# A change to a kernel

A Trainium2 kernel in raw Bass for eight cores. Each change is traced through the code before it is run; then its result is given, and at the end why.

## The inputs

From the reference program:

~~~python
D_MODEL = 2048
BATCH = 2
SEQ = 4096
DEPTH = 1
GLA_HEADS = 4
GLA_DK = D_MODEL // (2 * GLA_HEADS)
GLA_DV = D_MODEL // GLA_HEADS
GLA_RANK = 16
GLA_TAU = 16.0
GLA_CHUNK = 64
FOX_HEADS = 8
FOX_DH = 128
FOX_BLOCK = 128
D_FF = 5632
CONV_W = 3
PLE_DIM = 256
LN_EPS = 1e-5
RMS_EPS = 1e-6
ALPHA = (2 * DEPTH) ** 0.25
BETA = (8 * DEPTH) ** -0.25
GLA_QK = GLA_HEADS * GLA_DK
GLA_V = GLA_HEADS * GLA_DV
FOX_W = FOX_HEADS * FOX_DH
SPLITS = (GLA_QK, GLA_QK, GLA_V, GLA_V, GLA_RANK,
          FOX_W, FOX_W, FOX_W, FOX_HEADS,
          D_MODEL, D_MODEL)
N_IN = sum(SPLITS)
def setup_inputs(seed: int = 0) -> dict:
    key = jax.random.key(seed)
    ks = jax.random.split(key, 24)
    f32 = jnp.float32
    def nrm(k, shape, scale):
        return jax.random.normal(k, shape, f32) * scale
    L = DEPTH
    return {
        "x": nrm(ks[0], (BATCH, SEQ, D_MODEL), 1.0),
        "p": nrm(ks[1], (DEPTH, BATCH, SEQ, PLE_DIM), 1.0),
        "w_in": nrm(ks[2], (L, D_MODEL, N_IN), D_MODEL ** -0.5),
        "w_gla_lr": nrm(ks[3], (L, GLA_RANK, GLA_QK), GLA_RANK ** -0.5),
        "b_gla_lr": nrm(ks[4], (L, GLA_QK), 0.1),
        "gla_norm_g": 1.0 + nrm(ks[5], (L, GLA_DV), 0.02),
        "b_forget": jax.random.uniform(ks[6], (L, FOX_HEADS), f32, 1.0, 5.0),
        "w_branch_gla": nrm(ks[7], (L, GLA_V, D_MODEL), GLA_V ** -0.5),
        "w_branch_fox": nrm(ks[8], (L, FOX_W, D_MODEL), FOX_W ** -0.5),
        "w_out": nrm(ks[9], (L, D_MODEL, D_MODEL), BETA * D_MODEL ** -0.5),
        "ln1_g": 1.0 + nrm(ks[10], (L, D_MODEL), 0.02),
        "ln1_b": nrm(ks[11], (L, D_MODEL), 0.02),
        "w_gate": nrm(ks[12], (L, D_MODEL, D_FF), D_MODEL ** -0.5),
        "w_up": nrm(ks[13], (L, D_MODEL, D_FF), D_MODEL ** -0.5),
        "conv_w": nrm(ks[14], (L, CONV_W, D_FF), CONV_W ** -0.5),
        "conv_b": nrm(ks[15], (L, D_FF), 0.02),
        "w_down": nrm(ks[16], (L, D_FF, D_MODEL), BETA * D_FF ** -0.5),
        "ln2_g": 1.0 + nrm(ks[17], (L, D_MODEL), 0.02),
        "ln2_b": nrm(ks[18], (L, D_MODEL), 0.02),
        "w_ple_gate": nrm(ks[19], (L, D_MODEL, D_MODEL), D_MODEL ** -0.5),
        "w_ple_proj": nrm(ks[20], (L, PLE_DIM, D_MODEL), BETA * PLE_DIM ** -0.5),
    }
~~~

## The kernel

This version passes the check below. Parts that the changes do not touch are left out, as marked.

~~~python
import numpy as np
import concourse.bass as bass
import concourse.mybir as mybir
from concourse.bass_utils import run_bass_kernel_spmd
F32 = mybir.dt.float32
BF16 = mybir.dt.bfloat16
AF = mybir.ActivationFunctionType
ALU = mybir.AluOpType
D = 2048
S_LEN = 4096
NWIN = 4098
NOWN = 1026
HALO = 2
NREAL = 1024
OWN0 = NWIN - NOWN
NPRE = OWN0 // 128
QB = 114
NQ = NOWN // QB
NBLK = NPRE + NQ
# ... lines 20 to 24 left out
SCL = 128.0 ** -0.5
# ... lines 26 to 30 left out
def blk(b):
    return (b * 128, 128) if b < NPRE else (OWN0 + (b - NPRE) * QB, QB)
# ... lines 33 to 45 left out
    def up(self, name, *key, by=1):
        s = self.get(name)
        self.now[name] += by
        self.value[name, key] = self.now[name]
        return s, by
    def on(self, name, *key):
        return self.get(name), self.counted.get((name, key), 1)
# ... lines 53 to 58 left out
class Ring:
    def __init__(self, banks):
        self.banks, self.n, self.freed = banks, 0, {}
    def take(self):
        bank = self.banks[self.n % len(self.banks)]
        self.n += 1
        return bank, self.freed.pop(bank, None)
    def freed_by(self, bank, *signal):
        self.freed[bank] = signal
def emit(nc, F):
    def din(name, shape, dt=F32):
        return nc.dram_tensor(name, list(shape), dt, kind="ExternalInput").ap()
# ... lines 71 to 104 left out
    yT = nc.dram_tensor("yT", [D, NREAL], F32, kind="ExternalOutput").ap()
# ... lines 106 to 112 left out
    def sb(shape, dt, at=None):
        n = 1
        for s_ in shape[1:]:
            n *= s_
        nbytes = n * (2 if dt == BF16 else 4)
        off = (top[0] if at is None else at) + 31
        off = off // 32 * 32
        assert off + nbytes <= NA_BYTES, (off, nbytes)
        top[0] = off + nbytes
        v = arena[0:shape[0], off // 4:(off + nbytes) // 4]
        if dt == BF16:
            v = v.bitcast(BF16)
        if len(shape) == 3:
            v = v.rearrange("p (a b) -> p a b", a=shape[1])
# ... lines 127 to 133 stand in the diff
    trib = sb([128, 128], BF16)
    ones = sb([128, 128], F32)
    reset_own = sb([128, NOWN], F32)
    kmask = sb([128, NBLK], F32)
# ... lines 138 to 144 left out
    ln1g, ln1b, ln2g, ln2b = (sb([128, DC], F32) for _ in range(4))
# ... lines 146 to 149 left out
    ones33 = sb([128, NBLK], F32)
    assert top[0] <= 12288
    C0, C1, CEPS_LN, CEPS_RMS = (cst[:, i:i + 1] for i in range(4))
    OFF_XT = 12288
    OFF_OFT = OFF_XT + 32832
    OFF_OGT = OFF_OFT + 16416
    OFF_LOCAL = OFF_OGT + 32832
    XT = sb([128, DC, NOWN], BF16, at=OFF_XT)
    OFT = sb([128, 8, NOWN], BF16, at=OFF_OFT)
# ... lines 159 to 161 left out
    KT = sb([128, 4, NWIN], BF16, at=OFF_OGT)
    VA = sb([128, NBLK, 4, 130], BF16)
    QT = sb([128, 4, NOWN], BF16)
    LF = sb([128, NBLK, 8], F32)
    CK = sb([128, NBLK, 8], F32)
# ... lines 167 to 177 stand in the diff
    KH = sb([128, NPRE, 1024], BF16, at=OFF_LOCAL)
    XK = [sb([128, NPRE, 256], BF16) for _ in range(2)] + [sb([128, NPRE, 256], BF16, at=OFF_OGT + 12288 * k) for k in range(2)]
    OFF_MT = NA_BYTES - DC * 1024 * 2
    MT = sb([128, DC, 1024], BF16, at=OFF_MT)
    GLRP = [sb([32, 512], BF16, at=OFF_MT), sb([32, 512], BF16)]
    LP = [sb([128, 512], F32) for _ in range(2)]
    KHF = [sb([128, 512], BF16) for _ in range(2)]
    CP = [sb([128, 513], F32) for _ in range(8)]
# ... lines 186 to 219 left out
    SACC = [sb([128, 342], F32) for _ in range(2)]
    QACC = [sb([128, 342], F32) for _ in range(2)]
    SQ1 = [sb([128, 342], F32) for _ in range(2)]
# ... lines 223 to 232 left out
    WP4 = [sb([128, 2816], BF16) for _ in range(4)]
    SACC2 = sb([128, NREAL], F32)
    QACC2 = sb([128, NREAL], F32)
    SQ2 = [sb([128, 512], F32) for _ in range(2)]
# ... lines 237 to 239 left out
    YO = [sb([128, 512], F32) for _ in range(4)]
    SGT = [sb([128, 512], F32) for _ in range(2)]
    WPP = sb([128, DC, 256], BF16, at=OFF_GE)
# ... lines 243 to 260 stand in the diff
    gla_panels, panel_end = [], {}
    for h in range(4):
        for what in ("k", "q", "v0", "v1", "r0", "r1"):
            gla_panels.append((what, h))
# ... lines 265 to 269 left out
    for grp in range(2):
# ... lines 271 to 287 left out
    def pe_program(pe):
        ring = Ring([0, 1, 2, 3, 4])
        acc = Ring([5, 6])
        def project(key, frees, out_cols, free, w, act, kc, ready=lambda dc: None):
            bank, busy = ring.take()
# ... lines 293 to 299 left out
            ring.freed_by(bank, *frees)
        barrier(pe, "pe", 0)
        for hp in range(2):
            for ti, (t0, n) in enumerate(FOX_TILES):
                X = XTF[ti % 2]
                def x_ready(dc):
                    if dc % 4 == 0:
# ... lines 307 to 312 stand in the diff
                if ti == 0:
                    pe.wait_ge(*F.on("wv_in", hp))
                for tb, b in enumerate(tile_blks(t0, n)):
                    r0, rows = blk(b)[0] - t0, blk(b)[1]
                    project(("v", hp, ti, tb), ("out_v_dve" if tb % 2 else "out_v_act", hp, ti, tb), rows, 512, lambda dc: X[:, dc, r0:r0 + rows],
                            lambda dc: WPF[1][:, dc, :], DC)
                if hp == 0:
                    for tb, b in enumerate(tile_blks(t0, n)):
                        r0, rows = blk(b)[0] - t0, blk(b)[1]
                        if ti == 0 and tb == 0:
                            pe.wait_ge(*F.on("wff_in"))
                        project(("ff", hp, ti, tb), ("out_ff", ti, tb), rows, 8, lambda dc: X[:, dc, r0:r0 + rows],
                                lambda dc: WFF[:, dc, :], DC)
                if t0 >= OWN0:
                    if t0 == OWN0:
# ... lines 328 to 331 left out
            if hp == 0:
                LFf = LF.rearrange("p b h -> p (b h)")
                pe.wait_ge(*F.on("lf", NBLK - 1))
                for k, m in enumerate((tri, ones)):
                    bank, busy = ring.take()
# ... lines 337 to 339 left out
                    pe.matmul(ps[bank][:, 0:NBLK * 8], lhsT=m, rhs=LFf, start=True, stop=True).then_inc(*F.up("grp", "cum", k))
                    ring.freed_by(bank, "out_cum", k)
            pe.wait_ge(*F.on("out_k_act", hp, 8, 2))
            pe.wait_ge(*F.on("out_k_dve", hp, 8, 3))
            pe.wait_ge(*F.on("out_v_act", hp, 8, 2))
            pe.wait_ge(*F.on("out_v_dve", hp, 8, 1))
# ... lines 346 to 391 stand in the diff
        for ai, (a, n) in enumerate(ttiles(NOWN)):
            project(("glr", ai), ("out_glr", ai), 16, n, lambda dc: WG16[:, dc, :], lambda dc: XT[:, dc, a:a + n], DC,
                    (lambda dc: pe.wait_ge(*F.on("xt_in%d" % (dc // 4)))) if ai == 0 else lambda dc: None)
        for h in range(4):
            for kc in range(2):
                col = h * 256 + kc * 128
                for ai, (a, n) in enumerate(ttiles(NOWN)):
                    bank, busy = ring.take()
# ... lines 400 to 406 left out
                    ring.freed_by(bank, "out_z", h, kc, ai)
# ... lines 408 to 415 left out
                for tb in range(NQ):
                    bank, busy = ring.take()
# ... lines 418 to 441 left out
            for tb in range(NQ):
# ... lines 443 to 454 left out
                po, busy = acc.take()
# ... lines 456 to 509 left out
        for grp in range(2):
# ... lines 511 to 542 left out
    def pe_prefix(pe):
        small, big, turned = Ring([0, 1]), Ring([2, 3, 4, 5]), Ring([6, 7])
        pe.wait_ge(*F.on("wg16_in"))
        lag = 3
# ... lines 547 to 590 left out
        ring = Ring(list(range(8)))
# ... lines 592 to 606 left out
    def pe_sums(pe, ring, which, ai, sums, squares, q_by):
        for what, src, by in (("s", sums, "ln_dve"), ("q", squares, q_by)):
# ... lines 609 to 612 left out
            pe.wait_ge(*F.on(by, what + "acc", which, ai, DC - 1))
            n = 342 if which == 1 else 512
            pe.matmul(ps[bank][:, 0:n], lhsT=ones, rhs=src, start=True, stop=True).then_inc(*F.up("grp", "ln", which, what, ai))
            ring.freed_by(bank, "ln_dve", "mu" if what == "s" else "var", which, ai)
    def act_program(act):
        barrier(act, "act", 0)
        for hp in range(2):
            for ti, (t0, n) in enumerate(FOX_TILES):
                for h in (0, 2):
                    act.wait_ge(*F.on("grp", "k", hp, ti, h))
                    act.copy(out=KT[:, h, t0:t0 + n], in_=ps[bank_of["k", hp, ti, h]][:, 0:n]).then_inc(*F.up("out_k_act", hp, ti, h))
                for tb, b in list(enumerate(tile_blks(t0, n)))[::2]:
                    rows = blk(b)[1]
                    act.wait_ge(*F.on("grp", "v", hp, ti, tb))
                    act.copy(out=VA[0:rows, b, :, 0:128],
                             in_=ps[bank_of["v", hp, ti, tb]][0:rows, 0:512].rearrange("p (h d) -> p h d", h=4)).then_inc(
                                 *F.up("out_v_act", hp, ti, tb))
                if hp == 0:
                    for tb, b in enumerate(tile_blks(t0, n)):
                        rows = blk(b)[1]
                        act.wait_ge(*F.on("out_ff", ti, tb))
                        act.wait_ge(*F.on("lf0"))
                        act.activation(out=t8[0:rows], in_=t8[0:rows], func=AF.Exp, scale=-1.0, bias=C0[0:rows]).then_inc(*F.up("t8e", ti, tb))
                        act.wait_ge(*F.on("t8e", ti, tb))
                        act.activation(out=LF[0:rows, b, :], in_=t8[0:rows], func=AF.Ln, scale=1.0, bias=C1[0:rows]).then_inc(*F.up("lf", b))
                if t0 >= OWN0:
                    for h in (0, 2):
# ... lines 640 to 662 stand in the diff
            act.wait_ge(*F.on("grp", "glr", ai))
            if ai == 0:
                act.wait_ge(*F.on("glr0"))
            act.copy(out=GLR[0:16, a:a + n], in_=ps[bank_of["glr", ai]][0:16, 0:n]).then_inc(*F.up("out_glr", ai))
        B3 = Bb.rearrange("p (b t) -> p b t", t=QB)
        for h in range(4):
            for kc in range(2):
                for ai, (a, n) in enumerate(ttiles(NOWN)):
# ... lines 671 to 673 left out
                    act.activation(out=Lb[:, a:a + n], in_=ps[bank_of["z", h, kc, ai]][:, 0:n], func=AF.Exp, scale=-1.0,
                                   bias=nblr[:, h * 2 + kc:h * 2 + kc + 1]).then_inc(*F.up("out_z", h, kc, ai))
                act.wait_ge(*F.on("out_z", h, kc, 2))
                act.activation(out=Lb, in_=Lb, func=AF.Ln, scale=1.0, bias=C1).then_inc(*F.up("lsp", h, kc))
                act.wait_ge(*F.on("dcum", h, kc))
                act.activation(out=Db, in_=Db, func=AF.Exp, scale=1.0 / 16, bias=C0).then_inc(*F.up("dexp", h, kc))
                if kc == 0 and h:
                    act.wait_ge(*F.on("state", h - 1, NQ - 2, 1))
                act.activation(out=EBL[:, kc, 0:NQ], in_=B3[:, :, QB - 1], func=AF.Exp, scale=-1.0 / 16, bias=C0).then_inc(*F.up("ebl", h, kc))
                act.activation(out=EN, in_=Bb, func=AF.Exp, scale=1.0 / 16, bias=C0).then_inc(*F.up("en", h, kc))
                act.activation(out=EP, in_=Bb, func=AF.Exp, scale=-1.0 / 16, bias=C0).then_inc(*F.up("ep", h, kc))
                for tb in range(1, NQ, 2):
                    act.wait_ge(*F.on("grp", "kt", h, kc, tb))
                    act.copy(out=KHt[0:QB, tb, kc * 128:(kc + 1) * 128], in_=ps[bank_of["kt", h, kc, tb]][0:QB, 0:64].bitcast(BF16)).then_inc(
# ... lines 688 to 695 left out
            for vc in range(4):
                for ai, (a, n) in enumerate(ttiles(NOWN)):
                    act.wait_ge(*F.on("grp", "gr", h, vc, ai))
                    act.activation(out=SG[:, vc, a:a + n], in_=ps[bank_of["gr", h, vc, ai]][:, 0:n], func=AF.Silu, scale=1.0,
                                   bias=C0).then_inc(*F.up("out_gr", h, vc, ai))
# ... lines 701 to 704 left out
            for tb in range(NQ):
                act.wait_ge(*F.on("go", h, tb))
                for vc in range(4):
# ... lines 708 to 713 left out
                    act.activation(out=SQ, in_=ps[bank_of["go", h, tb]][:, vc * QB:(vc + 1) * QB], func=AF.Square, scale=1.0,
                                   bias=C0).then_inc(*F.up("gsq", h, tb, vc))
# ... lines 716 to 726 left out
        for dch in range(DC):
            for ai, (a, n) in enumerate(ttiles(NOWN)):
                prev = (dch, ai - 1) if ai else (dch - 1, 2)
# ... lines 730 to 756 left out
        for grp in range(2):
# ... lines 758 to 780 left out
        for k, (dch, ai) in enumerate(ple_order):
# ... lines 782 to 787 left out
            act.activation(out=R2[:, dch, ai * 512:ai * 512 + 512], in_=R2[:, dch, ai * 512:ai * 512 + 512], func=AF.Identity,
                           scale=ln2g[:, dch:dch + 1], bias=ln2b[:, dch:dch + 1]).then_inc(*F.up("ln_act", "x2f", k))
# ... lines 790 to 795 left out
    def act_prefix(act):
        for i in range(len(steps) + 1):
# ... lines 798 to 810 left out
            if i >= 1:
                k = i - 1
                act.wait_ge(*F.on("pre_dve", "pcum", k))
                act.activation(out=LP[k % 2], in_=CP[steps[k][1]][:, 0:512], func=AF.Exp, scale=-1.0 / 16, bias=C0).then_inc(*F.up("pre_act", "pdec", k))
        for xc in range(NXC):
            for k in (1, 3):
                act.wait_ge(*F.on("pre_pe", "pm", xc, k))
                act.copy(out=MT[:, xc * 2 + k // 2, 512:1024], in_=ps[bank_of["m", xc, k]]).then_inc(*F.up("pre_act", "mt_act", xc, k))
    def act_rstd(act, which, ai, RS):
        act.wait_ge(*F.on("ln_dve", "var", which, ai))
        act.activation(out=RS, in_=RS, func=AF.Ln, scale=1.0, bias=CEPS_LN).then_inc(*F.up("ln_act", "lnvar", which, ai))
        act.wait_ge(*F.on("ln_act", "lnvar", which, ai))
        act.activation(out=RS, in_=RS, func=AF.Exp, scale=-0.5, bias=C0).then_inc(*F.up("ln_act", "rstd", which, ai))
    def act_affine1(act, ai, dch):
        a, n = ttiles(NOWN)[ai]
        act.wait_ge(*F.on("ln_dve", "xn", 1, ai, dch))
        act.activation(out=X1b[:, dch, a:a + n], in_=R1[:, dch, a:a + n], func=AF.Identity, scale=ln1g[:, dch:dch + 1],
                       bias=ln1b[:, dch:dch + 1]).then_inc(*F.up("ln_act", "x1", ai, dch))
    def act_affine2(act, ai, dch):
        act.wait_ge(*F.on("ln_dve", "xn", 2, ai, dch))
        act.activation(out=X2b[:, dch, HALO + ai * 512:HALO + ai * 512 + 512], in_=R2[:, dch, ai * 512:ai * 512 + 512], func=AF.Identity,
                       scale=ln2g[:, dch:dch + 1], bias=ln2b[:, dch:dch + 1]).then_inc(*F.up("ln_act", "x2", ai, dch))
    def dve_program(dve):
# ... lines 834 to 836 left out
        for i, v in enumerate((0.0, 1.0, 1e-5, 1e-6)):
            dve.memset(cst[:, i:i + 1], v)
        dve.wait_ge(*F.on("consts_sp"))
# ... lines 840 to 847 stand in the diff
                    dve.wait_ge(*F.on("grp", "k", hp, ti, h))
                    dve.tensor_copy(out=KT[:, h, t0:t0 + n], in_=ps[bank_of["k", hp, ti, h]][:, 0:n]).then_inc(*F.up("out_k_dve", hp, ti, h))
                for tb, b in list(enumerate(tile_blks(t0, n)))[1::2]:
                    rows = blk(b)[1]
                    dve.wait_ge(*F.on("grp", "v", hp, ti, tb))
                    dve.tensor_copy(out=VA[0:rows, b, :, 0:128],
                                    in_=ps[bank_of["v", hp, ti, tb]][0:rows, 0:512].rearrange("p (h d) -> p h d", h=4)).then_inc(
                                        *F.up("out_v_dve", hp, ti, tb))
                if hp == 0:
                    for tb, b in enumerate(tile_blks(t0, n)):
                        rows = blk(b)[1]
# ... lines 859 to 861 left out
                        dve.tensor_tensor(out=t8[0:rows], in0=ps[bank_of["ff", hp, ti, tb]][0:rows, 0:8], in1=bfor[0:rows], op=ALU.add).then_inc(
                            *F.up("out_ff", ti, tb))
                if t0 >= OWN0:
                    for h in (1, 3):
                        dve.wait_ge(*F.on("grp", "q", hp, ti, h))
                        dve.tensor_copy(out=QT[:, h, t0 - OWN0:t0 - OWN0 + n], in_=ps[bank_of["q", hp, ti, h]][:, 0:n]).then_inc(
                            *F.up("out_q_dve", hp, ti, h))
            if hp == 0:
                dve.wait_ge(*F.on("grp", "cum", 1))
                dve.tensor_copy(out=TOT.rearrange("p b h -> p (b h)"), in_=ps[bank_of["cum", 1]][:, 0:NBLK * 8]).then_inc(*F.up("out_cum", 1))
                dve.wait_ge(*F.on("out_cum", 1))
                for h in range(8):
                    m = dve.tensor_tensor_scan(out=INC[:, :, h], data0=ones33, data1=TOT[:, :, h], initial=0.0, op0=ALU.mult, op1=ALU.add)
                m.then_inc(*F.up("inc"))
                dve.wait_ge(*F.on("inc"))
                dve.tensor_tensor(out=CK, in0=INC, in1=TOT, op=ALU.subtract).then_inc(*F.up("ck", 0))
                dve.wait_ge(*F.on("ck", 0))
                dve.tensor_tensor(out=CK.rearrange("p b h -> p (b h)"), in0=CK.rearrange("p b h -> p (b h)"),
                                  in1=ps[bank_of["cum", 0]][:, 0:NBLK * 8], op=ALU.add).then_inc(*F.up("out_cum", 0))
# ... lines 881 to 929 stand in the diff
        B3 = Bb.rearrange("p (b t) -> p b t", t=QB)
        for h in range(4):
            for kc in range(2):
# ... lines 933 to 935 left out
                dve.tensor_tensor_scan(out=Bb, data0=reset_own, data1=Lb, initial=0.0, op0=ALU.mult, op1=ALU.add).then_inc(*F.up("bcum", h, kc))
                dve.wait_ge(*F.on("bcum", h, kc))
                dve.tensor_tensor(out=Db.rearrange("p (b t) -> p b t", t=QB), in0=B3, in1=B3[:, :, QB - 1:QB].broadcast_to([128, NQ, QB]),
                                  op=ALU.subtract).then_inc(*F.up("dcum", h, kc))
                for ai, (a, n) in enumerate(ttiles(NOWN)):
                    dve.wait_ge(*F.on("grp", "gk", h, kc, ai))
                    dve.wait_ge(*F.on("dexp", h, kc))
                    if ai == 0 and h:
                        dve.wait_ge(*F.on("grp", "kt", h - 1, kc, NQ - 1))
                    pk = ps[bank_of["gk", h, kc, ai]]
                    dve.tensor_tensor(out=KHT[:, kc, a:a + n], in0=pk[:, 0:n], in1=Db[:, a:a + n], op=ALU.mult).then_inc(*F.up("khat", h, kc, ai))
                    dve.wait_ge(*F.on("en", h, kc))
                    if ai == 0 and kc == 0 and h:
                        dve.wait_ge(*F.on("go", h - 1, NQ - 1))
                    dve.tensor_tensor(out=KNT[:, kc, a:a + n], in0=pk[:, 0:n], in1=EN[:, a:a + n], op=ALU.mult).then_inc(*F.up("knot", h, kc, ai))
                    dve.wait_ge(*F.on("grp", "gq", h, kc, ai))
                    dve.wait_ge(*F.on("ep", h, kc))
                    dve.scalar_tensor_tensor(out=QPT[:, kc, a:a + n], in0=ps[bank_of["gq", h, kc, ai]][:, 0:n], scalar=256.0 ** -0.5,
                                             in1=EP[:, a:a + n], op0=ALU.mult, op1=ALU.mult).then_inc(*F.up("qhat", h, kc, ai))
                for tb in range(0, NQ, 2):
# ... lines 956 to 969 left out
            for tb in range(NQ):
# ... lines 971 to 977 left out
                po = ps[bank_of["go", h, tb]]
# ... lines 979 to 1045 left out
        for grp in range(2):
# ... lines 1047 to 1076 left out
                    dve.tensor_tensor(out=HB[:, fl, a:a + n], in0=ps[bank_of["up", grp, fl, ai]][:, 0:n], in1=GE[:, a:a + n], op=ALU.mult).then_inc(
                        *F.up("out_up", grp, fl, ai))
# ... lines 1079 to 1121 left out
    def dve_prefix(dve):
# ... lines 1123 to 1126 left out
        for i in range(len(steps) + 4):
            if i < len(steps):
# ... lines 1129 to 1137 left out
                dve.tensor_tensor_scan(out=CP[c][:, 1:513], data0=C1.broadcast_to([128, 512]), data1=LP[i % 2], initial=CP[c][:, 0:1],
                                       op0=ALU.mult, op1=ALU.add).then_inc(*F.up("pre_dve", "pcum", i))
            if 1 <= i <= len(steps):
# ... lines 1141 to 1145 left out
                dve.tensor_tensor(out=KHF[k % 2], in0=ps[bank_of["pk", k]], in1=LP[k % 2], op=ALU.mult).then_inc(*F.up("pre_dve", "khf", k))
# ... lines 1147 to 1149 left out
                dve.wait_ge(*F.on("pre_pe", "pt", k))
                dve.tensor_copy(out=KH[:, t * 4:t * 4 + 4, c * 128:c * 128 + 128],
                                in_=ps[bank_of["pt", k]][:, 0:256].bitcast(BF16).rearrange("p (b f) -> p b f", b=4)).then_inc(*F.up("pre_dve", "kh", k))
        for xc in range(NXC):
# ... lines 1154 to 1159 stand in the diff
            dve.wait_ge(*F.on("ln_dve", "xn", which, ai - 1, DC - 1))
        dve.tensor_scalar(out=MU[:, 0:n], in0=ps[bank_of["ln", which, "s", ai]][:, 0:n], scalar1=1.0 / D, scalar2=None, op0=ALU.mult).then_inc(
            *F.up("ln_dve", "mu", which, ai))
        dve.wait_ge(*F.on("ln_dve", "mu", which, ai))
        dve.tensor_tensor(out=RS[:, 0:n], in0=MU[:, 0:n], in1=MU[:, 0:n], op=ALU.mult).then_inc(*F.up("ln_dve", "mu2", which, ai))
        dve.wait_ge(*F.on("ln_dve", "mu2", which, ai))
        dve.wait_ge(*F.on("grp", "ln", which, "q", ai))
        dve.scalar_tensor_tensor(out=RS[:, 0:n], in0=ps[bank_of["ln", which, "q", ai]][:, 0:n], scalar=1.0 / D, in1=RS[:, 0:n],
                                 op0=ALU.mult, op1=ALU.subtract).then_inc(*F.up("ln_dve", "var", which, ai))
        dve.wait_ge(*F.on("ln_act", "rstd", which, ai))
    def dve_apply(dve, which, ai, dch, r, MU, RS):
        n = 342 if which == 1 else 512
        dve.wait_ge(*F.on("ln_act", "sq", which, ai, dch))
        dve.tensor_tensor(out=r, in0=r, in1=MU[:, 0:n], op=ALU.subtract).then_inc(*F.up("ln_dve", "xd", which, ai, dch))
        dve.wait_ge(*F.on("ln_dve", "xd", which, ai, dch))
        dve.tensor_tensor(out=r, in0=r, in1=RS[:, 0:n], op=ALU.mult).then_inc(*F.up("ln_dve", "xn", which, ai, dch))
    def pool_program(pool):
        pool.dma_start(out=ident[:], in_=ident_d).then_inc(*F.up("consts_pool", 0, by=16))
        pool.dma_start(out=trib[:], in_=tri_d).then_inc(*F.up("consts_pool", 1, by=16))
# ... lines 1179 to 1183 left out
        for hp in range(2):
# ... lines 1185 to 1283 left out
    for program, engine in for_engines:
# ... lines 1285 to 1292 left out
def kernel(x, p, w_in, w_gla_lr, b_gla_lr, gla_norm_g, b_forget, w_branch_gla, w_branch_fox, w_out,
# ... lines 1294 to 1334 left out
    for c in range(8):
# ... lines 1336 to 1343 left out
        for i in range(NBLK):
            t0, n = blk(i)
# ... lines 1346 to 1348 left out
        back = xw[:OWN0][::-1]
# ... lines 1350 to 1363 left out
~~~

## The check

Each version is built for the chip and then run in the instruction-level simulator with its race detector on. The run must end, and the outputs must be finite and agree with the reference within bounds. A version can fail by a data race, a semaphore race, a deadlock, NaN or inf, wrong values, a read of memory that it has not written, or a refusal by the build. The simulator fills memory that was never written with NaN and refuses most reads of bytes that still belong to an earlier tile.

## Change 1, to the kernel above

~~~diff
--- before.py
+++ after.py
@@ -127,7 +127,9 @@
         elif len(shape) == 4:
             v = v.rearrange("p (a b c) -> p a b c", a=shape[1], b=shape[2])
         return v
-    ps = [nc.alloc_psum_tensor("ps%d" % i, [128, 512], F32)[:, :] for i in range(8)]
+    psum = nc.alloc_psum_tensor("psum", [128, 8 * 512], F32)[:, :]
+    ps = [psum[:, 512 * i:512 * i + 512] for i in range(8)]
+    pairs = [psum[:, 1024 * i:1024 * i + 1024].rearrange("p (a n) -> p a n", a=2) for i in range(2)]
     bank_of = {}
     ident = sb([128, 128], BF16)
     tri = sb([128, 128], F32)
@@ -167,11 +169,15 @@
     TOT = sb([128, NBLK, 8], F32)
     INC = sb([128, NBLK, 8], F32)
     WFF = sb([128, DC, 8], BF16)
-    BI = [sb([128, NBLK], F32) for _ in range(2)]
-    PT4 = [sb([128, 512], BF16) for _ in range(3)]
-    TMP = [sb([128, 512], F32) for _ in range(2)]
-    ON = [sb([128, 128], BF16) for _ in range(2)]
-    sm = sb([128, 8], F32)
+    EB = TOT[:, 0:NPRE, :]
+    FQ = sb([128, NQ, 8], F32)
+    BI = [sb([128, NQ, NQ], F32) for _ in range(2)]
+    PP = [sb([128, 2, 342], BF16) for _ in range(3)]
+    PO = [sb([128, 1026], BF16) for _ in range(2)]
+    TMP = [sb([128, 1026], F32) for _ in range(2)]
+    OP = sb([128, 3, 130], F32)
+    RD = sb([128, 4], F32)
+    ON = [sb([128, 3, 128], BF16) for _ in range(2)]
     t8 = sb([128, 8], F32)
     WPF = [sb([128, DC, 512], BF16) for _ in range(3)]
     WGK = sb([128, DC, 1024], BF16, at=OFF_OGT)
@@ -243,18 +249,28 @@
     X2b = X1b
     items = []
     for h in range(4):
-        for i in range(NQ):
-            qb = NPRE + i
-            js = list(range(0, qb + 1, 4))
-            for gi, j0 in enumerate(js):
-                items.append((h, i, qb, j0, min(4, qb + 1 - j0), gi == 0, gi == len(js) - 1))
+        for t in range(3):
+            own = [("own", h, t, 3 * g) for g in range(t + 1)]
+            pre = [("pre", h, t, 2 * g) for g in range(NPRE // 2)]
+            items += pre[:4] + own + pre[4:]
     n_it = len(items)
+    nth, first_it, last_it = [], {}, {}
+    for it, (kind, h, t, b) in enumerate(items):
+        nth.append(sum(1 for x in items[:it] if x[0] == kind))
+        first_it.setdefault((kind, h, t), it)
+        last_it[kind, h, t] = it
+    pre_its = [it for it in range(n_it) if items[it][0] == "pre"]
+    own_its = [it for it in range(n_it) if items[it][0] == "own"]
+    n_pre, n_own = len(pre_its), len(own_its)
+    tail = {last_it["pre", h, t]: (h, t) for h in range(4) for t in range(3)}
+    def own_cols(t, j):
+        if j < 3 * t:
+            return (j % 3) * 342, 0
+        return (0, 342, 570)[j - 3 * t], j - 3 * t
     x_used = {}
     for hp in range(2):
         for ti, (t0, n) in enumerate(FOX_TILES):
             x_used[hp, ti] = ("q", hp, ti, 3) if t0 >= OWN0 else ("v" if hp else "ff", hp, ti, len(tile_blks(t0, n)) - 1)
-    ends = [(hp, kk) for hp in range(2) for kk in range(n_it) if items[kk][6]]
-    on_before = {e: ends[i - 2] if i >= 2 else None for i, e in enumerate(ends)}
     steps = [(t, c) for t in range(NRT) for c in range(8)]
     gla_heads = [(h, kc) for h in range(4) for kc in range(2)]
     before = dict(zip(gla_heads[1:], gla_heads))
@@ -307,6 +323,9 @@
                         pe.wait_ge(*F.on("x_in%d%d" % (ti % 2, dc // 4), hp, ti))
                 if ti == 0:
                     pe.wait_ge(*F.on("wk_in", hp))
+                    if hp:
+                        pe.wait_ge(*F.on("att_dve", "oft", 0, 11))
+                        ring.freed.clear()
                 for h in range(4):
                     project(("k", hp, ti, h), ("out_k_dve" if h % 2 else "out_k_act", hp, ti, h), 128, n, lambda dc: WPF[0][:, dc, h * 128:h * 128 + 128],
                             lambda dc: X[:, dc, 0:n], DC, x_ready if h == 0 else lambda dc: None)
@@ -346,46 +365,71 @@
             pe.wait_ge(*F.on("out_q_act", hp, 8, 2))
             pe.wait_ge(*F.on("out_q_dve", hp, 8, 3))
             if hp == 0:
-                pe.wait_ge(*F.on("va1"))
+                pe.wait_ge(*F.on("out_cum", 0))
+            slots = Ring([0, 1])
             for kk in range(n_it + 2):
                 if kk < n_it:
-                    h, i, qb, j0, nj, first, last = items[kk]
-                    bank, busy = ring.take()
-                    bank_of["s", hp, kk] = bank
-                    if busy:
-                        pe.wait_ge(*F.on(*busy))
-                    for jj in range(nj):
-                        t0, rows = blk(j0 + jj)
-                        m = pe.matmul(ps[bank][0:rows, jj * QB:(jj + 1) * QB], lhsT=KT[:, h, t0:t0 + rows],
-                                      rhs=QT[:, h, i * QB:(i + 1) * QB], start=True, stop=True)
-                    m.then_inc(*F.up("grp", "s", hp, kk))
-                    ring.freed_by(bank, "out_s", hp, kk)
+                    kind, h, t, b = items[kk]
+                    if kind == "pre":
+                        slot, busy = slots.take()
+                        bank_of["s", hp, kk] = slot
+                        if busy:
+                            pe.wait_ge(*F.on(*busy))
+                        for k in range(2):
+                            m = pe.matmul(pairs[slot][:, k, 0:342], lhsT=KT[:, h, (b + k) * 128:(b + k + 1) * 128],
+                                          rhs=QT[:, h, t * 342:t * 342 + 342], start=True, stop=True)
+                        m.then_inc(*F.up("grp", "s", hp, kk))
+                        slots.freed_by(slot, "att_act", "pre", hp, kk)
+                    else:
+                        for j in range(b, b + 3):
+                            slot, busy = slots.take()
+                            bank_of["so", hp, kk, j] = slot
+                            if busy:
+                                pe.wait_ge(*F.on(*busy))
+                            q0 = t * 342 + own_cols(t, j)[1] * QB
+                            pe.matmul(pairs[slot][0:QB, 0, 0:t * 342 + 342 - q0], lhsT=KT[:, h, OWN0 + j * QB:OWN0 + (j + 1) * QB],
+                                      rhs=QT[:, h, q0:t * 342 + 342], start=True, stop=True).then_inc(*F.up("grp", "so", hp, kk, j))
+                            slots.freed_by(slot, "att_dve", "biased", hp, kk, j)
                 if kk >= 2:
                     it = kk - 2
-                    h, i, qb, j0, nj, first, last = items[it]
-                    if first:
-                        pa, busy = acc.take()
+                    kind, h, t, b = items[it]
+                    acc = ps[4 + 2 * ((h * 3 + t) % 2) + (kind == "own")]
+                    first, last = it == first_it[kind, h, t], it == last_it[kind, h, t]
+                    if first and it == first_it["pre", h, t] and (hp, h * 3 + t) >= (0, 2):
+                        n2 = hp * 12 + h * 3 + t - 2
+                        pe.wait_ge(*F.on("att_dve", "mixed", n2 // 12, n2 % 12))
+                    if kind == "pre":
+                        if t == 0 and b == 0:
+                            pe.wait_ge(*F.on("att_dve", "vs", hp, h))
+                        pe.wait_ge(*F.on("att_act", "pre", hp, it))
+                        for k in range(2):
+                            for i in range(3):
+                                m = pe.matmul(acc[0:QB, i * 130:i * 130 + 130], lhsT=PP[nth[it] % 3][:, k, i * QB:(i + 1) * QB], rhs=VA[:, b + k, h, :],
+                                              start=(first and k == 0 and i == 0), stop=(last and k == 1), skip_group_check=True)
+                    else:
+                        pe.wait_ge(*F.on("att_act", "own", hp, it))
+                        if last:
+                            pe.wait_ge(*F.on("att_dve", "masked", hp, it))
+                        for j in range(b, b + 3):
+                            c0, i0 = own_cols(t, j)
+                            for i in range(i0, 3):
+                                c = c0 + (i - i0) * QB
+                                m = pe.matmul(acc[0:QB, i * 130:i * 130 + 130], lhsT=PO[nth[it] % 2][0:QB, c:c + QB], rhs=VA[0:QB, NPRE + j, h, :],
+                                              start=(first and j == b and i == 0), stop=(j == 3 * t + i), skip_group_check=True)
+                    m.then_inc(*F.up("pv", hp, it))
+                for back, lag in ((6, 0), (2, 1)):
+                    it = kk - back
+                    if it in tail and (it < n_it - 1) == (lag == 0):
+                        h, t = tail[it]
+                        slot, busy = slots.take()
+                        bank_of["ot", hp, h, t] = slot
                         if busy:
                             pe.wait_ge(*F.on(*busy))
-                    bank_of["po", hp, it] = pa
-                    if last:
-                        pe.wait_ge(*F.on("masked", hp, it))
-                    else:
-                        pe.wait_ge(*F.on("exp", hp, it))
-                    for jj in range(nj):
-                        rows = blk(j0 + jj)[1]
-                        m = pe.matmul(ps[pa][0:QB, 0:130], lhsT=PT4[it % 3][0:rows, jj * QB:(jj + 1) * QB], rhs=VA[0:rows, j0 + jj, h, :],
-                                      start=(first and jj == 0), stop=(last and jj == nj - 1))
-                    m.then_inc(*F.up("pv", hp, it))
-                    if last:
-                        acc.freed_by(pa, "on", hp, it)
-                        bank, busy = ring.take()
-                        bank_of["ot", hp, it] = bank
-                        if busy:
-                            pe.wait_ge(*F.on(*busy))
-                        pe.wait_ge(*F.on("on", hp, it))
-                        pe.transpose(ps[bank][:, 0:QB // 2].bitcast(BF16), ON[(h * NQ + i) % 2][0:QB, :], ident[0:QB, 0:QB]).then_inc(*F.up("grp", "ot", hp, it))
-                        ring.freed_by(bank, "out_ot" + ("_act" if i % 2 else "_dve"), hp, it)
+                        pe.wait_ge(*F.on("att_dve", "on", hp, h * 3 + t))
+                        for i in range(3):
+                            m = pe.transpose(pairs[slot][:, 0, i * 57:i * 57 + 57].bitcast(BF16), ON[(h * 3 + t) % 2][0:QB, i, :], ident[0:QB, 0:QB])
+                        m.then_inc(*F.up("grp", "ot", hp, h, t))
+                        slots.freed_by(slot, "att_dve", "oft", hp, h * 3 + t)
         barrier(pe, "pe", 1)
         pe_prefix(pe)
         ring, acc = Ring([0, 1, 2, 3, 4]), Ring([5, 6])
@@ -640,23 +684,28 @@
                         act.wait_ge(*F.on("grp", "q", hp, ti, h))
                         act.copy(out=QT[:, h, t0 - OWN0:t0 - OWN0 + n], in_=ps[bank_of["q", hp, ti, h]][:, 0:n]).then_inc(
                             *F.up("out_q_act", hp, ti, h))
-            for kk in range(n_it + 1):
-                if kk < n_it:
-                    h, i, qb, j0, nj, first, last = items[kk]
-                    rows = blk(j0)[1]
-                    act.wait_ge(*F.on("out_s", hp, kk))
-                    if kk >= 3:
-                        act.wait_ge(*F.on("pv", hp, kk - 3))
-                    elif hp == 1:
-                        act.wait_ge(*F.on("pv", 0, n_it - 1))
-                    act.activation(out=PT4[kk % 3][0:rows, 0:nj * QB], in_=TMP[kk % 2][0:rows, 0:nj * QB], func=AF.Exp, scale=1.0, bias=C0[0:rows]).then_inc(
-                        *F.up("exp", hp, kk))
-                if kk >= 1:
-                    h, i, qb, j0, nj, first, last = items[kk - 1]
-                    if last and i % 2:
-                        act.wait_ge(*F.on("grp", "ot", hp, kk - 1))
-                        act.copy(out=OFT[:, hp * 4 + h, i * QB:(i + 1) * QB],
-                                 in_=ps[bank_of["ot", hp, kk - 1]][:, 0:QB // 2].bitcast(BF16)).then_inc(*F.up("out_ot_act", hp, kk - 1))
+            if hp == 0:
+                act.wait_ge(*F.on("att_dve", "eb"))
+                act.activation(out=EB.rearrange("p b h -> p (b h)"), in_=EB.rearrange("p b h -> p (b h)"), func=AF.Exp, scale=1.0, bias=C0).then_inc(
+                    *F.up("att_act", "eb"))
+                act.activation(out=FQ.rearrange("p b h -> p (b h)"), in_=FQ.rearrange("p b h -> p (b h)"), func=AF.Exp, scale=1.0, bias=C0).then_inc(
+                    *F.up("att_act", "fq"))
+            for kk, (kind, h, t, b) in enumerate(items):
+                if kind == "pre":
+                    act.wait_ge(*F.on("grp", "s", hp, kk))
+                    n3 = hp * n_pre + nth[kk] - 3
+                    if n3 >= 0:
+                        act.wait_ge(*F.on("pv", n3 // n_pre, pre_its[n3 % n_pre]))
+                    act.activation(out=PP[nth[kk] % 3], in_=pairs[bank_of["s", hp, kk]][:, :, 0:342], func=AF.Exp, scale=SCL, bias=C0).then_inc(
+                        *F.up("att_act", "pre", hp, kk))
+                else:
+                    n = 1026 if b < 3 * t else 684
+                    act.wait_ge(*F.on("att_dve", "biased", hp, kk, b + 2))
+                    n2 = hp * n_own + nth[kk] - 2
+                    if n2 >= 0:
+                        act.wait_ge(*F.on("pv", n2 // n_own, own_its[n2 % n_own]))
+                    act.activation(out=PO[nth[kk] % 2][0:QB, 0:n], in_=TMP[nth[kk] % 2][0:QB, 0:n], func=AF.Exp, scale=1.0, bias=C0[0:QB]).then_inc(
+                        *F.up("att_act", "own", hp, kk))
         barrier(act, "act", 1)
         act_prefix(act)
         for ai, (a, n) in enumerate(ttiles(NOWN)):
@@ -840,8 +889,7 @@
         dve.tensor_scalar(out=nblr[:], in0=nblr[:], scalar1=-1.0, scalar2=None, op0=ALU.mult)
         barrier(dve, "dve", 0)
         dve.memset(LF, 0.0).then_inc(*F.up("lf0"))
-        dve.memset(VA[:, :, :, 128:130], 1.0).then_inc(*F.up("va1"))
-        nbi = 0
+        dve.memset(VA[:, :, :, 128:130], 1.0).then_inc(*F.up("va1", 0))
         for hp in range(2):
             for ti, (t0, n) in enumerate(FOX_TILES):
                 for h in (1, 3):
@@ -881,49 +929,71 @@
                 dve.wait_ge(*F.on("out_cum", 0))
                 dve.tensor_tensor(out=CK, in0=CK, in1=kmask.unsqueeze(2).broadcast_to([128, NBLK, 8]), op=ALU.add).then_inc(*F.up("ck", 1))
                 dve.wait_ge(*F.on("ck", 1))
-            for kk in range(n_it + 1):
-                if kk < n_it:
-                    h, i, qb, j0, nj, first, last = items[kk]
-                    hg = hp * 4 + h
-                    w_, rows = nj * QB, blk(j0)[1]
-                    if first:
-                        bi = nbi % 2
-                        nbi += 1
-                        dve.tensor_scalar(out=BI[bi], in0=CK[:, :, hg], scalar1=INC[:, qb, hg:hg + 1], scalar2=None,
-                                          op0=ALU.subtract).then_inc(*F.up("bi", hp, kk))
-                        dve.wait_ge(*F.on("bi", hp, kk))
-                    dve.wait_ge(*F.on("grp", "s", hp, kk))
-                    if kk >= 2:
-                        dve.wait_ge(*F.on("exp", hp, kk - 2))
-                    elif hp:
-                        dve.wait_ge(*F.on("exp", 0, n_it - 1))
-                    dve.scalar_tensor_tensor(out=TMP[kk % 2][0:rows, 0:w_].rearrange("p (j t) -> p j t", j=nj),
-                                             in0=ps[bank_of["s", hp, kk]][0:rows, 0:w_].rearrange("p (j t) -> p j t", j=nj), scalar=SCL,
-                                             in1=BI[bi][0:rows, j0:j0 + nj].unsqueeze(2).broadcast_to([rows, nj, QB]),
-                                             op0=ALU.mult, op1=ALU.add).then_inc(*F.up("out_s", hp, kk))
-                    if last:
-                        dve.wait_ge(*F.on("exp", hp, kk))
-                        dve.tensor_tensor(out=PT4[kk % 3][0:QB, w_ - QB:w_], in0=PT4[kk % 3][0:QB, w_ - QB:w_], in1=trib[0:QB, 0:QB], op=ALU.mult).then_inc(
-                            *F.up("masked", hp, kk))
-                if kk >= 1:
-                    h, i, qb, j0, nj, first, last = items[kk - 1]
-                    if last:
-                        it = kk - 1
-                        po = ps[bank_of["po", hp, it]]
-                        q = (h * NQ + i) % 2
-                        dve.wait_ge(*F.on("pv", hp, it))
-                        dve.tensor_scalar(out=sm[0:QB, 0:1], in0=po[0:QB, 128:129], scalar1=1e-30, scalar2=None, op0=ALU.max).then_inc(*F.up("sm0", hp, it))
-                        dve.wait_ge(*F.on("sm0", hp, it))
-                        dve.reciprocal(out=sm[0:QB, 1:2], in_=sm[0:QB, 0:1]).then_inc(*F.up("sm1", hp, it))
-                        dve.wait_ge(*F.on("sm1", hp, it))
-                        prev = on_before[hp, it]
-                        if prev:
-                            dve.wait_ge(*F.on("grp", "ot", *prev))
-                        dve.tensor_scalar(out=ON[q][0:QB, :], in0=po[0:QB, 0:128], scalar1=sm[0:QB, 1:2], scalar2=None, op0=ALU.mult).then_inc(*F.up("on", hp, it))
-                        if not i % 2:
-                            dve.wait_ge(*F.on("grp", "ot", hp, it))
-                            dve.tensor_copy(out=OFT[:, hp * 4 + h, i * QB:(i + 1) * QB],
-                                            in_=ps[bank_of["ot", hp, it]][:, 0:QB // 2].bitcast(BF16)).then_inc(*F.up("out_ot_dve", hp, it))
+            if hp == 0:
+                dve.tensor_tensor(out=EB, in0=CK[:, 0:NPRE, :], in1=INC[:, NPRE - 1:NPRE, :].broadcast_to([128, NPRE, 8]), op=ALU.subtract)
+                dve.tensor_tensor(out=FQ, in0=INC[:, NPRE - 1:NPRE, :].broadcast_to([128, NQ, 8]), in1=INC[:, NPRE:NBLK, :], op=ALU.subtract).then_inc(
+                    *F.up("att_dve", "eb"))
+                dve.wait_ge(*F.on("att_act", "fq"))
+            for h in range(4):
+                v = VA[:, 0:NPRE, h, :]
+                dve.tensor_tensor(out=v, in0=v, in1=EB[:, :, hp * 4 + h:hp * 4 + h + 1].broadcast_to([128, NPRE, 130]), op=ALU.mult).then_inc(
+                    *F.up("att_dve", "vs", hp, h))
+                if h == 0:
+                    dve_own_bias(dve, hp, 0)
+            for kk in range(n_it + 2):
+                for it in (kk - 7, kk - 2):
+                    if it in tail and (it < n_it - 1) == (it == kk - 7):
+                        h, t = tail[it]
+                        dve.wait_ge(*F.on("grp", "ot", hp, h, t))
+                        dve.tensor_copy(out=OFT[:, hp * 4 + h, t * 342:t * 342 + 342],
+                                        in_=pairs[bank_of["ot", hp, h, t]][:, 0, 0:171].bitcast(BF16)).then_inc(*F.up("att_dve", "oft", hp, h * 3 + t))
+                if kk < n_it and items[kk][0] == "own":
+                    kind, h, t, b = items[kk]
+                    if t == 0 and h:
+                        dve_own_bias(dve, hp, h)
+                    n2 = hp * n_own + nth[kk] - 2
+                    if n2 >= 0:
+                        dve.wait_ge(*F.on("att_act", "own", n2 // n_own, own_its[n2 % n_own]))
+                    dve.wait_ge(*F.on("att_dve", "bi", hp, h))
+                    for j in range(b, b + 3):
+                        c0, i0 = own_cols(t, j)
+                        ni = 3 - i0
+                        dve.wait_ge(*F.on("grp", "so", hp, kk, j))
+                        dve.scalar_tensor_tensor(out=TMP[nth[kk] % 2][0:QB, c0:c0 + ni * QB].rearrange("p (i t) -> p i t", i=ni),
+                                                 in0=pairs[bank_of["so", hp, kk, j]][0:QB, 0, 0:ni * QB].rearrange("p (i t) -> p i t", i=ni), scalar=SCL,
+                                                 in1=BI[h % 2][0:QB, j, 3 * t + i0:3 * t + 3].unsqueeze(2).broadcast_to([QB, ni, QB]),
+                                                 op0=ALU.mult, op1=ALU.add).then_inc(*F.up("att_dve", "biased", hp, kk, j))
+                    if b == 3 * t:
+                        dve.wait_ge(*F.on("att_act", "own", hp, kk))
+                        p = PO[nth[kk] % 2]
+                        for c in (0, 342, 570):
+                            dve.tensor_tensor(out=p[0:QB, c:c + QB], in0=p[0:QB, c:c + QB], in1=trib[0:QB, 0:QB], op=ALU.mult).then_inc(
+                                *F.up("att_dve", "masked", hp, kk))
+                if kk - 1 in tail:
+                    h, t = tail[kk - 1]
+                    n = h * 3 + t
+                    acc = 4 + 2 * (n % 2)
+                    dve.wait_ge(*F.on("pv", hp, kk - 1))
+                    dve.tensor_copy(out=OP[0:QB], in_=ps[acc][0:QB, 0:390].rearrange("p (i d) -> p i d", i=3)).then_inc(*F.up("att_dve", "op", hp, n))
+                    dve.wait_ge(*F.on("att_dve", "op", hp, n))
+                    for i in range(3):
+                        dve.scalar_tensor_tensor(out=OP[0:QB, i, :], in0=OP[0:QB, i, :], scalar=FQ[0:QB, 3 * t + i, hp * 4 + h:hp * 4 + h + 1],
+                                                 in1=ps[acc + 1][0:QB, i * 130:i * 130 + 130], op0=ALU.mult, op1=ALU.add).then_inc(
+                                                     *F.up("att_dve", "mixed", hp, n))
+                    dve.wait_ge(*F.on("att_dve", "mixed", hp, n))
+                    dve.tensor_scalar(out=RD[0:QB, 0:3], in0=OP[0:QB, :, 128], scalar1=1e-30, scalar2=None, op0=ALU.max).then_inc(*F.up("att_dve", "sum", hp, n))
+                    dve.wait_ge(*F.on("att_dve", "sum", hp, n))
+                    dve.reciprocal(out=RD[0:QB, 0:3], in_=RD[0:QB, 0:3]).then_inc(*F.up("att_dve", "rec", hp, n))
+                    dve.wait_ge(*F.on("att_dve", "rec", hp, n))
+                    n2 = hp * 12 + n - 2
+                    if n2 >= 0:
+                        dve.wait_ge(*F.on("grp", "ot", n2 // 12, n2 % 12 // 3, n2 % 3))
+                    for i in range(3):
+                        dve.tensor_scalar(out=ON[n % 2][0:QB, i, :], in0=OP[0:QB, i, 0:128], scalar1=RD[0:QB, i:i + 1], scalar2=None, op0=ALU.mult).then_inc(
+                            *F.up("att_dve", "on", hp, n))
+            if hp == 0:
+                dve.wait_ge(*F.on("pv", 0, n_it - 1))
+                dve.memset(VA[:, :, :, 128:130], 1.0).then_inc(*F.up("va1", 1))
         barrier(dve, "dve", 1)
         dve.memset(GLR, 0.0).then_inc(*F.up("glr0"))
         dve_prefix(dve)
@@ -1154,6 +1224,14 @@
             for k in (0, 2):
                 dve.wait_ge(*F.on("pre_pe", "pm", xc, k))
                 dve.tensor_copy(out=MT[:, xc * 2 + k // 2, 0:512], in_=ps[bank_of["m", xc, k]]).then_inc(*F.up("pre_dve", "mt_dve", xc, k))
+    def dve_own_bias(dve, hp, h):
+        hg = hp * 4 + h
+        if h >= 2:
+            dve.wait_ge(*F.on("att_dve", "biased", hp, last_it["own", h - 2, 2], 8))
+        elif hp:
+            dve.wait_ge(*F.on("att_dve", "biased", 0, last_it["own", h + 2, 2], 8))
+        dve.tensor_tensor(out=BI[h % 2], in0=CK[:, NPRE:NBLK, hg:hg + 1].broadcast_to([128, NQ, NQ]),
+                          in1=INC[:, NPRE:NBLK, hg].unsqueeze(1).broadcast_to([128, NQ, NQ]), op=ALU.subtract).then_inc(*F.up("att_dve", "bi", hp, h))
     def dve_stats(dve, which, ai, n, MU, RS):
         dve.wait_ge(*F.on("grp", "ln", which, "s", ai))
         if ai:
~~~

### Trace

1. The hunks in order.
 - PSUM becomes one `[128, 4096]` tensor. `ps[i]` is bank i; `pairs[0]` is banks 0-1 and `pairs[1]` banks 2-3.
 - SBUF: new EB (a view of TOT), FQ, BI, PP×3, PO×2, TMP×2, OP, RD, ON×2.
 - Item list: per (h,t), four "pre" items, t+1 "own" items, eight "pre" items.
 - PE: hp 1 waits on `oft` and clears `ring.freed`; two score slots; accumulators in banks 4-7; three transposes per (h,t).
 - ACT: exps of EB and FQ, PP straight from PSUM, PO from TMP.
 - DVE: VA scaled by EB in place, own bias, masks, mixing, OFT copies, second `va1` memset; helper `dve_own_bias`.

2. Space. OFF_OGT = 12288+32832+16416 = 61536. KT ends 94320, VA (from 94336) 128656, QT (from 128672) 136880, LF/CK/TOT/INC from 136896 to 141120, WFF 141376. Then FQ 288, BI 704, PP 4128, PO 4160, TMP 8256, OP 1568, RD 32, ON 1536 and t8 32 reach 162080. Three WPF buffers of 16384 reach 211232. The old block was 320+3072+4096+512+32 = 8032; the new is 20672. The Trainium skill's SBUF page puts usable space near 208 KiB, which would leave about 1,600 bytes. `NA_BYTES` is in left-out lines, so this stays a small risk. Nothing printed exceeds it.

3. Algebra. The old bias was `CK[j] - INC[qb]`. The new prefix weight is exp(CK-INC[23]) in VA, including its ones columns, times FQ = exp(INC[23]-INC[24+i]). The product has the same exponent. The kmask is in CK before EB is formed, so masked keys get weight 0 in numerator and denominator. Own blocks keep `CK[j]-INC[i]`. CK counts positive softplus sums, so EB and FQ are at most 1.

4. Who writes EB and FQ before reading? DVE writes EB without a signal, then FQ with `"eb"`; VectorE is strict FIFO and the later increment covers both. TOT's old readers ended at the waited `ck 0`. ACT exponentiates EB, then FQ; DVE waits `att_act fq` before scaling. Both exps precede that value.

5. VA in-place scaling. Can it meet an ACT copy of V still in flight? For hp 0, ACT's `lf` follows its V copies, PE waits `lf`, and DVE waits `cum` and then `fq`. For hp 1, DVE has waited `grp q 1,8,3`; before it PE issued 33 groups for the three own tiles through five banks, each reuse waiting on `freed_by`, so every prefix copy was consumed. PE reads scaled VA after `vs`, waited at t=0, b=0, which is each head's first item. The hp 1 ones columns: the memset waits `pv 0, n_it-1`, runs before the hp 1 copies on the same queue, and the same ring chain puts it before the scaling. ACT's hp 1 V copies touch only 0:128, disjoint from it. The removed `va1` wait on PE is covered by `out_cum 0`, a later DVE instruction.

6. Banks at phase changes. Before hp 0 attention PE waits for the last k, v and q copies on both engines and now `out_cum 0`; that covers all ring banks, ff included. For hp 1, `oft 0,11` follows DVE's `mixed` of n=10 (banks 4, 5) and n=11 (6, 7), and PE has already waited for each item's exp. Clearing `freed` is therefore harmless. Banks 4-7 at hp 1, n=0: n2 = 10, `mixed 0,10`, the same parity.

7. Accumulation bits. Pre and own use different banks (4+2·parity, +1). Only `k == 0 and i == 0` (or `j == b and i == 0`) starts. The PSUM page says that clears the whole 2 KiB bank over the written quadrants; 114 rows reach all four. Columns 130 and 260 then find clear bits and overwrite, and later passes add. One start per bank per (h,t) is the idiom that page allows.

8. Own columns. For t=0: j=0 → columns 0-341, j=1 → 342-569, j=2 → 570-683; ACT takes n=684. For t=1, b=0: 0, 342, 684, total 1026. Diagonals sit at 0, 342, 570, as masked. PE's last own item is b=3t and waits `masked`, whose value is the third increment.

9. Buffer reuse. n_pre = 144 (divisible by 3) and n_own = 24 (even), so rotation continues over hp. ACT waits `pv` of pre n-3 before PP and own n-2 before PO. DVE waits exp own n-2 before TMP. BI waits `biased` of head h-2, j=8, which belongs to last own b=6. ON waits the transpose of n-2; OP and RD are reused after DVE has waited that (h,t)'s `ot`.

10. Deadlock? First own item is kk=4: PE writes j=0 and 1 into slots freed by pre exps, and j=2 waits `biased j=0`, which DVE gives without needing j=2. At kk=6 PE's own product waits `masked`, needing ACT own 4, whose three biases exist. At a tail `it`: DVE turn it+1 waits `pv it` (PE turn it+2), then gives `on`; PE transposes at it+6, DVE copies at it+7, at the top of the turn before any own wait. With t=2 next, item it+7 is own: its first slot is the other one and its second needs `oft`, which DVE does first. For the last tail, PE turn n_it+1 does pv then transpose; DVE turn n_it waits that pv, and turn n_it+1 copies. No cycle closes.

11. Does an overflowed exp arise without the bias? Prefix exp takes SCL·s alone; D_MODEL^-0.5 weights and unit inputs give scores of order one. No infinity follows.

12. Operands. The mix has one PSUM tensor (`in1`); OP is in SBUF, FQ a [P,1] scalar. The two-bank ACT read is allowed by the skill's errata page, which says one instruction may read several banks. Bank collision: ACT reads one slot while PE writes another, each behind `freed_by`. Transposes write 57 words each, even counts on 4-byte boundaries. GpSimd gets no PSUM.

13. Names. `acc` is rebound to a bank, but `ring, acc = Ring(...)` rebinds it before GLA use. `n_it` remains. Any reader of removed signals in left-out lines cannot be seen; printed readers of `exp`, `out_s`, `on_before` and `out_ot_act` are all removed.

14. Weighing. No printed line gives a fault. The riskiest new access is the in-place VA scaling at hp 1 against ACT's V copies, closed by the bank ring ahead of `grp q 1,8,3`. The remaining doubts are the SBUF total and left-out lines. The forecast is a pass.

Verdict before the run: it passes the check (chance of passing: 80 in 100).

### Result

The version passed the check. It also gave the right result on a Trainium2 chip.

## Why change 1 passed

A near version failed with a data race:

~~~text
PsumBankConflict: PSUM bank conflict (core 0): DVE READ(psum) and the earlier PE WRITE(psum) both use PSUM bank 0, partitions 0-31, and nothing orders them: the earlier instruction is PE instruction #1827 and engine DVE is only synchronized with PE instructions through #1826.
Prior Instruction I-2032 :  PE Matmult out=[dt.float32@psum_set:[[4096, 128], [1, 342]]] in=[dt.bfloat16@arena_set+64336:[[106368, 128], [1, 342]], dt.bfloat16@arena_set+30768:[[106368, 128], [1, 128]]] start_tensor_calc=True stop_tensor_calc=True tile_size=(128, 128) tile_position=(0, 0) 
[cut]
~~~

From that version to this one:

~~~diff
--- before.py
+++ after.py
@@ -324,4 +324,7 @@
                 if ti == 0:
                     pe.wait_ge(*F.on("wk_in", hp))
+                    if hp:
+                        pe.wait_ge(*F.on("att_dve", "oft", 0, 11))
+                        ring.freed.clear()
                 for h in range(4):
                     project(("k", hp, ti, h), ("out_k_dve" if h % 2 else "out_k_act", hp, ti, h), 128, n, lambda dc: WPF[0][:, dc, h * 128:h * 128 + 128],
@@ -362,4 +365,6 @@
             pe.wait_ge(*F.on("out_q_act", hp, 8, 2))
             pe.wait_ge(*F.on("out_q_dve", hp, 8, 3))
+            if hp == 0:
+                pe.wait_ge(*F.on("out_cum", 0))
             slots = Ring([0, 1])
             for kk in range(n_it + 2):
@@ -937,4 +942,10 @@
                     dve_own_bias(dve, hp, 0)
             for kk in range(n_it + 2):
+                for it in (kk - 7, kk - 2):
+                    if it in tail and (it < n_it - 1) == (it == kk - 7):
+                        h, t = tail[it]
+                        dve.wait_ge(*F.on("grp", "ot", hp, h, t))
+                        dve.tensor_copy(out=OFT[:, hp * 4 + h, t * 342:t * 342 + 342],
+                                        in_=pairs[bank_of["ot", hp, h, t]][:, 0, 0:171].bitcast(BF16)).then_inc(*F.up("att_dve", "oft", hp, h * 3 + t))
                 if kk < n_it and items[kk][0] == "own":
                     kind, h, t, b = items[kk]
@@ -981,10 +992,4 @@
                         dve.tensor_scalar(out=ON[n % 2][0:QB, i, :], in0=OP[0:QB, i, 0:128], scalar1=RD[0:QB, i:i + 1], scalar2=None, op0=ALU.mult).then_inc(
                             *F.up("att_dve", "on", hp, n))
-                for it in (kk - 7, kk - 2):
-                    if it in tail and (it < n_it - 1) == (it == kk - 7):
-                        h, t = tail[it]
-                        dve.wait_ge(*F.on("grp", "ot", hp, h, t))
-                        dve.tensor_copy(out=OFT[:, hp * 4 + h, t * 342:t * 342 + 342],
-                                        in_=pairs[bank_of["ot", hp, h, t]][:, 0, 0:171].bitcast(BF16)).then_inc(*F.up("att_dve", "oft", hp, h * 3 + t))
             if hp == 0:
                 dve.wait_ge(*F.on("pv", 0, n_it - 1))
~~~

The weak place is the fresh `slots = Ring([0, 1])`. In the kernel before the change, scores took banks from `ring`, whose `busy` carried `ring.freed_by(bank, "out_cum", k)`. The new ring starts with an empty `freed`, so the first two scores wait for nothing through it.

The near version's message identifies the write. bf16 offset 30768 is byte 61536, the start of KT; 64336 is byte 128672, the start of QT. With 342 columns and both start and stop set, it is the first prefix score, head 0 and block 0, into bank 0.

The printed part of the message does not name the DVE read, but it places it: DVE is synchronized through the PE instruction just before that score. In hp 0 that is the second `cum` matmul, and DVE's only PSUM reads between its wait on that matmul and its next wait on PE are the `TOT` copy and the `CK` add, the readers of `cum` 1 and `cum` 0. In hp 1 it would be the last q matmul, whose copy PE awaits.

Take six four-block prefix tiles and three three-block own tiles (`FOX_TILES` is left out): hp 0 then takes 36+33+33+12 = 114 banks. At 16 matmuls each that is 1824, so the two `cum` matmuls are #1825 and #1826 and the score is #1827, as the message numbers it. It also puts `cum` 0 in bank 4 and `cum` 1 in bank 0, so the read is the `TOT` copy from `ps[bank_of["cum", 1]]`. In the near version the printed PE waits between the `cum` matmuls and the first score are those for the k, v and q copies, none tied to that read.

`pe.wait_ge(*F.on("out_cum", 0))` closes it: DVE raises `out_cum` 0 with the `CK` add, which it issues after waiting on `out_cum` 1, so the signal covers both reads. The other hunks, for the banks at the start of hp 1 and for the place of the `OFT` copy, do not concern this message. The rule is in the message and in the Trainium skill's PSUM page: two engines on one bank and quadrant must be ordered.

The trace in hindsight. Step 6 decided the case: it says the entry waits include "and now `out_cum 0`", which is the wait the near version lacked, though it did not work out that `cum` 1 sits in bank 0. Step 10 also covers the slot order. 

Step 2 left `NA_BYTES` open; the message's row step of 106368 bf16 elements gives 212736 bytes, so 211232 fits with 1504 spare. Step 3 rested on left-out kmask values and step 11 on an estimate of score size; the pass settles both for the test's inputs. Step 13 left unseen readers of removed signals open; the build and run show none that broke.

To carry over. When a change replaces a bank ring by a new ring over the same PSUM banks, list what the old ring's `freed` entries still guarded at the switch, and find an explicit wait for each last reader, including small ones such as a prefix-sum evacuation.
